# A change to a kernel

A Trainium2 kernel in raw Bass. Each change is traced through the code before it is run; then its result is given, and at the end why.

## The inputs

From the reference program:

~~~python
D_MODEL = 1024
BATCH = 1
SEQ = 256
DEPTH = 1
N_META = 16
POOL_WIDTH = D_MODEL // 2
POOL_WINDOWS = (2, 4, 8, 16)
POOL_GROUP = POOL_WIDTH // len(POOL_WINDOWS)
N_HEADS = 8
HEAD_DIM = 64
ATTN_WIDTH = N_HEADS * HEAD_DIM
Q_BLOCK = 128
RMS_EPS = 1e-6
IN_SIZES = (POOL_WIDTH, POOL_WIDTH, ATTN_WIDTH, ATTN_WIDTH, ATTN_WIDTH, ATTN_WIDTH, N_HEADS, D_MODEL, D_MODEL)
N_IN = 2 * POOL_WIDTH + 4 * ATTN_WIDTH + N_HEADS + 2 * D_MODEL
DEPTH_2 = 2
CHUNK = 64
EPS = 1e-6
N_A_LAYERS = DEPTH_2 // 2
N_B_LAYERS = DEPTH_2 - N_A_LAYERS
A_HEADS = 6
A_HEAD_DIM = 128
A_WIDTH = A_HEADS * A_HEAD_DIM
CONV_K = 4
B_HEADS = 6
QK_NOPE = 128
QK_ROPE = 64
V_HEAD = 128
Q_LORA = 256
KV_LORA = 256
B_WIDTH = B_HEADS * V_HEAD
ROPE_THETA = 10000.0
N_MEM = 256
MEM_HEADS = 4
MEM_HEAD_DIM = 64
MEM_WIDTH = MEM_HEADS * MEM_HEAD_DIM
D_FF = 2816
MIX_WIDTH = A_WIDTH + MEM_WIDTH
A_IN = 4 * A_WIDTH + 2 * A_HEADS + MEM_WIDTH
B_IN = Q_LORA + MEM_WIDTH
_drawn_inputs = setup_inputs
def setup_inputs(seed=0):
    out = dict(first_inputs(seed))
    for name, value in second_inputs(seed + 1).items():
        if name != "x":
            out[name + "_2"] = value
    return out
def setup_inputs(seed=0):
    import zlib
    import numpy as np
    out = dict(_drawn_inputs(seed))
    spreads = {}
    factors = {'norm_g': 4.756,
     'ffn1_norm_2': 4.481,
     'mix_norm_2': 3.507,
     'ffn2_norm_2': 5.605,
     'mem_norm_2': 8.0,
     'a_out_norm_2': 5.469,
     'b_q_norm_2': 8.0,
     'kv_in_norm_2': 8.0,
     'kv_lat_norm_2': 8.0,
     'final_norm_2': 2.814}
    for name, (base, spread) in spreads.items():
        noise = np.random.default_rng([zlib.crc32(name.encode()), seed]).standard_normal(out[name].shape)
        drawn = base * np.exp(spread * noise) if base else spread * noise
        out[name] = __import__('jax').numpy.asarray(drawn.astype(out[name].dtype))
    for name, factor in factors.items():
        out[name] = (out[name] * factor).astype(out[name].dtype)
    return out
~~~

## The kernel

This version passes the check below. Parts that the changes do not touch are left out, as marked.

~~~python
from contextlib import ExitStack
import numpy as np
import concourse.bass as bass
from concourse import mybir
F32 = mybir.dt.float32
F32R = mybir.dt.float32r
I32 = mybir.dt.int32
ALU = mybir.AluOpType
ACT = mybir.ActivationFunctionType
AX = mybir.AxisListType
P = 128
D = 1024
KC = D // P
SEQ = 256
META = 16
TOK = META + SEQ
FF = 2816
FT = FF // P
HEADS1, HD1 = 8, 64
DH, DK = 6, 128
# ... lines 21 to 41 left out
BLOCKS = [b for _, n, b in STREAM for _ in range(n)]
WHERE = [(name, i) for name, n, _ in STREAM for i in range(n)]
RAW = 4
# ... lines 45 to 63 left out
NORMS = [("in1", 8), ("mem", 8), ("end1", 8), ("ffn_a1", 8), ("mix_a", 8), ("ffn_a2", 8),
         ("kv", 8), ("kvlat", 2), ("mix_b", 8), ("ffn_b2", 8), ("end2", 8)]
NORM = {name: n for n, (name, _) in enumerate(NORMS)}
SQ0 = {name: sum(c for _, c in NORMS[:n]) for n, (name, _) in enumerate(NORMS)}
SPLITS = ["in1", "mem", "ffn_a1", "mix_a", "ffn_a2", "ffn_b1", "mix_b", "ffn_b2"]
XG0 = {name: 8 * n for n, name in enumerate(SPLITS)}
GAINS = ["in1", "end1", "mem", "ffn_a1", "mix_a", "ffn_a2", "kv", "ffn_b1", "mix_b", "ffn_b2", "end2"]
# ... lines 71 to 95 left out
FFN_FIRST = {"a1": 0, "a2": 0, "b1": 2, "b2": 0}
FFNS = ["a1", "a2", "b1", "b2"]
FFN_NORM = {"a1": "ffn_a1", "a2": "ffn_a2", "b1": "ffn_b1", "b2": "ffn_b2"}
FFN_THEN = {"a1": "mix_a", "a2": "kv", "b1": "mix_b", "b2": "end2"}
# ... lines 100 to 106 left out
def program(nc, dram, out):
    with ExitStack() as ctx:
        def place(name, at, shape, dtype=F32):
            return (nc.alloc_sbuf_tensor_at(name, list(shape), dtype, offset=at),
                    (at + int(np.prod(shape[1:])) * 4 + 31) // 32 * 32)
        x, at = place("x", (nc.sbuf_base + 31) // 32 * 32, [P, KC, SEQ])
        xg_hi, at = place("xg_hi", at, [P, KC, TOK], F32R)
        xg_lo, at = place("xg_lo", at, [P, KC, TOK], F32R)
        at_raw = at
        raw, at = place("raw", at, [P, RAW, 2, UNIT])
        w_hi, at = place("w_hi", at, [P, RING, UNIT], F32R)
        w_lo, at = place("w_lo", at, [P, RING, UNIT], F32R)
        acc, at = place("acc", at, [P, TOK])
        sq, at = place("sq", at, [P, 2, TOK])
        root, at = place("root", at, [P, TOK])
        rstd, at = place("rstd", at, [P, TOK])
        rstd_mem, at = place("rstd_mem", at, [P, SEQ])
        par, at = place("par", at, [P, N_PARAM])
        const, at = place("const", at, [P, N_CONST])
        mem_k, at = place("mem_k", at, [P, 2, 2, SEQ])
        mem_v, at = place("mem_v", at, [P, 2, 2, SEQ])
        cos, at = place("cos", at, [P, SEQ])
        sin, at = place("sin", at, [P, SEQ])
        small, at = place("small", at, [P, 96])
        ident_r, at = place("ident_r", at, [24, 24], F32R)
        free0 = at
        h_hi, at = place("h_hi", free0, [P, FT, SEQ], F32R)
        h_lo, at = place("h_lo", at, [P, FT, SEQ], F32R)
        mix_end = at
        gate_n, at = place("gate_n", at, [P, 2, SEQ])
        gate_s, at = place("gate_s", at, [P, 2, SEQ])
        hid, at_kv = place("hid", at, [P, 2, SEQ])
        xk_hi, at = place("xk_hi", at_kv, [P, KC, SEQ], F32R)
        xk_lo, at = place("xk_lo", at, [P, KC, SEQ], F32R)
        assert at <= nc.sbuf_usable_end
        c_kv, at = place("c_kv", free0 + 10 * 4 * SEQ, [P, 2, SEQ])
        c_hi, at = place("c_hi", at, [P, 2, SEQ], F32R)
        c_lo, at = place("c_lo", at, [P, 2, SEQ], F32R)
        rot_k, at = place("rot_k", at, [P, 2, SEQ])
        k_nope, at = place("k_nope", at_kv, [P, 6, SEQ])
        k_rope, at = place("k_rope", at, [P, 2, SEQ])
        v_mla, at = place("v_mla", at, [P, 2, 6 * P])
        assert at <= nc.sbuf_usable_end
        qz, at_k1 = place("qz", free0, [P, 8, SEQ])
        k1, at = place("k1", at_k1, [P, 4, TOK])
        v1, at = place("v1", at, [P, 2, 4, 192])
        v_meta, at = place("v_meta", at, [P, 512])
        v_turn, at = place("v_turn", at, [P, 64])
        s_meta, at = place("s_meta", at, [P, 2, P])
        pt1, at = place("pt1", at, [P, 640])
        z_attn, at_z = place("z_attn", at, [P, 4, SEQ])
        turns4, _ = place("turns4", at, [P, 4, SEQ])
        z_pool, at_u = place("z_pool", at_z, [P, 4, SEQ])
        u1, at = place("u1", at_u, [P, 4, TOK])
# ... lines 161 to 163 left out
        y1, at = place("y1", at_y, [P, 4, SEQ])
        assert at <= nc.sbuf_usable_end
        x0, at = place("x0", at_g, [P, KC, TOK])
        wf, at = place("wf", at, [P, 184])
        wf_hi, at = place("wf_hi", at, [P, 184], F32R)
        wf_lo, at = place("wf_lo", at, [P, 184], F32R)
        assert at <= at_m
        s1, at = place("s1", at_g, [P, 8, N_MASK1])
        pool_tmp, at = place("pool_tmp", at, [P, 2, TOK])
        assert at <= at_m
        cb, at = place("cb", at_m, [P, 8, TOK])
        bias, at = place("bias", at, [P, 2, N_MASK1])
        assert at <= nc.sbuf_usable_end
        lf, at = place("lf", at_z, [8, SEQ + META])
        lf2, at = place("lf2", at, [8, SEQ + META])
        c8, at = place("c8", at, [8, TOK])
        assert at <= at_u
        pos, at = place("pos", at_u, [P, SEQ], I32)
        ang, at = place("ang", at, [P, SEQ])
        turn, at = place("turn", at, [P, SEQ])
        assert at <= at_u + 4 * 4 * TOK
        pool_hi, at = place("pool_hi", free0, [P, 4, SEQ], F32R)
        pool_lo, at = place("pool_lo", at, [P, 4, SEQ], F32R)
        assert at <= at_k1
        y_hi, at = place("y_hi", at_u, [P, 8, SEQ], F32R)
        assert at <= at_g
        y_lo, at = place("y_lo", at_k1, [P, 8, SEQ], F32R)
        mem_hi, at = place("mem_hi", at_g, [P, KC, SEQ], F32R)
        mem_lo, at = place("mem_lo", at, [P, KC, SEQ], F32R)
        gated, at = place("gated", at_z, [P, 2, 512])
        merged, at = place("merged", at_y, [P, 2, SEQ])
        kqv, at = place("kqv", free0, [P, 18, SEQ])
        gate_a, at = place("gate_a", at, [P, DH, SEQ])
        qm_a, at_w = place("qm_a", at, [P, 2, SEQ])
        cx, at = place("cx", at_w, [P, 2, SEQ + 4])
        cy, at = place("cy", at, [P, 2, SEQ])
        csq, at_b = place("csq", at, [P, 4, SEQ])
        inv_x, at = place("inv_x", at_w, [P, 2, 512])
        inv_c, at = place("inv_c", at, [P, 2, 512])
        rhs1, at_l = place("rhs1", at_w, [P, DH, P])
        vn1, at_l = place("vn1", at_l, [P, DH, P])
        rows_lo, at_l = place("rows_lo", at_l, [24, SEQ], F32R)
        assert max(at, at_l) <= at_b
        ba, at_c = place("ba", at_b, [38, SEQ])
        rows_hi, _ = place("rows_hi", at_b, [24, SEQ], F32R)
        cols, at_s = place("cols", at_c, [P, 256])
        sp1, at = place("sp1", at_s, [38, SEQ])
        sp2, at = place("sp2", at, [38, SEQ])
        om_a, _ = place("om_a", at_s, [P, 2, SEQ])
        spread, at_d = place("spread", at, [P, DH, SEQ])
        p_a, at_p = place("p_a", at, [P, 2, 512])
        pt_a, at_p = place("pt_a", at_p, [P, 512])
        assert at_p <= at_d
        dec, at_n = place("dec", at_d, [P, DH, 2, SEQ])
        d_lo, at = place("d_lo", at_d, [P, 2 * DH, P])
        d_t, at = place("d_t", at, [P, 2 * DH, P])
        assert at <= at_n
        o_a, _ = place("o_a", at_d, [P, DH, SEQ])
        n_lo, at_a = place("n_lo", at_n, [P, 2 * DH, P])
        state, at = place("state", at_n, [P, DH, P])
        vn0, at = place("vn0", at, [P, DH, P])
        a_t, at = place("a_t", at_a, [P, 2 * DH, P])
        assert at <= nc.sbuf_usable_end
        wba, at = place("wba", at_a, [P, 394])
        wba_hi, at = place("wba_hi", at, [P, 394], F32R)
        wba_lo, at = place("wba_lo", at, [P, 394], F32R)
        assert at <= nc.sbuf_usable_end
        k_dec = [place(f"k_dec{i}", at_raw + (i * UNIT + KC * P) * 4, [P, 3, P])[0] for i in range(2)]
        cat_hi_a, at = place("cat_hi_a", free0, [P, 8, SEQ], F32R)
        cat_lo_a, at = place("cat_lo_a", at, [P, 8, SEQ], F32R)
        lat, at = place("lat", free0, [P, 2, SEQ])
        lat_hi, at = place("lat_hi", at, [P, 2, SEQ], F32R)
        lat_lo, at = place("lat_lo", at, [P, 2, SEQ], F32R)
        rot_s, at_s = place("rot_s", at, [P, 3, SEQ])
        qsq, _ = place("qsq", at, [P, 2, SEQ])
        cat_lo_b, at = place("cat_lo_b", at_s, [P, 8, SEQ], F32R)
        s_b, at = place("s_b", at, [P, 2, 512])
        pt_b, at = place("pt_b", at, [P, 512])
        qm_b, at = place("qm_b", at, [P, MEMH, SEQ])
        q_nope, at = place("q_nope", at, [P, 6, SEQ])
        q_rope, at = place("q_rope", at, [P, 3, SEQ])
        cat_hi_b, at = place("cat_hi_b", at, [P, 8, SEQ], F32R)
        assert at <= mix_end
        eps_c, one_c, half_c = small[:, 0:1], small[:, 1:2], small[:, 2:3]
        rc1, rcm = small[:, 4:7], small[:, 8:10]
        row_max, neg_max = small[:, 12:16], small[:, 16:20]
        row_sum, row_inv = small[:, 20:24], small[:, 24:28]
        q_var_c, q_scale, q_neg = small[:, 40:42], small[:, 42:44], small[:, 44:46]
        ba_col = cols[:, 0:76].rearrange("p (c r) -> p c r", c=2)
        b_col, g_col = ba_col[:, :, 0:6], ba_col[:, :, 32:38]
        sums = cols[:, 80:104].rearrange("p (c h) -> p c h", c=2)
        k_rate, k_root, kv_scale, k_neg, e_g, q_eps, o_sum = (
            cols[:, a:a + 12].rearrange("p (c h) -> p c h", c=2) for a in (104, 116, 128, 140, 152, 164, 208))
        g_last = cols[:, 184:190]
        o_inv = cols[:, 220:232]
        main = [ctx.enter_context(nc.psum_tensor(f"main{i}", [P, 512], F32)) for i in range(4)]
        side = [ctx.enter_context(nc.psum_tensor(f"side{i}", [P, 512], F32)) for i in range(4)]
        def sem(name):
            return ctx.enter_context(nc.semaphore(name))
        landed = [sem(f"landed{r}") for r in range(RAW)]
        hi_ready, lo_ready = sem("hi_ready"), sem("lo_ready")
        unit_used = sem("unit_used")
        evac = sem("evac")
        par_in, x_in, mem_in, pos_in, wf_in, wba_in, const_in, mask_in = (
            sem(n) for n in ("par_in", "x_in", "mem_in", "pos_in", "wf_in", "wba_in", "const_in", "mask_in"))
        x0_in = [sem("x0_in0"), sem("x0_in1")]
        sq_ready, acc_clear, acc_done = sem("sq_ready"), sem("acc_clear"), sem("acc_done")
        xh_ready, xg_ready = sem("xh_ready"), sem("xg_ready")
        qsq_ready, q_summed, q_var, q_scaled, cleared, pair_done, rope_cos = (
            sem(n) for n in ("qsq_ready", "q_summed", "q_var", "q_scaled", "cleared", "pair_done", "rope_cos"))
        xk_half, xk_ready = sem("xk_half"), sem("xk_ready")
        ss_ready, root_ready, rstd_ready = sem("ss_ready"), sem("root_ready"), sem("rstd_ready")
        dve_chain, act_chain, pool_chain = sem("dve_chain"), sem("act_chain"), sem("pool_chain")
        consts_set, ident_ready = sem("consts_set"), sem("ident_ready")
        small_hi, small_lo, extra_done = sem("small_hi"), sem("small_lo"), sem("extra_done")
        col_ready, col_copied = sem("col_ready"), sem("col_copied")
        f_ready, f_act, c_ready = sem("f_ready"), sem("f_act"), sem("c_ready")
# ... lines 281 to 316 left out
        def gain(name, m):
            return par[:, GAIN[name] + m:GAIN[name] + m + 1] if isinstance(m, int) else \
# ... lines 319 to 347 left out
        def _(sp):
            def load(s, off=0, step=None):
# ... lines 350 to 352 left out
                src = dram[name][i] if step is None else dram[name][step + i]
                sp.dma_start(raw[:, s % RAW, :, 0:BLOCKS[s] * P], src).then_inc(landed[s % RAW], 16)
            def load_all(name, n, first=0):
                s0 = FIRST_SLAB[name] + first
                turns = (n - first) // RAW if n - first >= 2 * RAW else 0
                if turns:
                    with sp.Fori(0, turns) as i:
                        for j in range(RAW):
                            load(s0 + j, i * (2 * RAW), i * RAW)
                for j in range(turns * RAW, n - first):
# ... lines 363 to 369 left out
            for name, n, _ in STREAM:
# ... lines 371 to 376 left out
        def _(act):
# ... lines 378 to 391 left out
            def slot(u, off=0):
                if u + RING < 2 * SLABS:
                    split_hi(u + RING, off)
            def square_free(c, off=0):
                if c >= 2:
                    act.wait_ge(acc_done, c - 1 + off)
            def square(src, n, c):
                act.activation(sq[:, c % 2, 0:n], src, ACT.Square).then_inc(sq_ready, 1)
            def scale_hi(dst, src, g):
                act.activation(dst, src, ACT.Copy, scale=g).then_inc(xh_ready, 1)
            def root_of(name, n, width=D):
                act.wait_ge(ss_ready, NORM[name] + 1)
                if NORM[name] > 0:
                    act.wait_ge(rstd_ready, NORM[name])
# ... lines 406 to 429 left out
            for k in range(KC):
                act.wait_ge(x0_in[k // (KC // 2)], 16)
                square_free(k)
                scale_hi(xg_hi[:, k, :], x0[:, k, :], gain("in1", k))
                square(x0[:, k, :], TOK, k)
# ... lines 435 to 443 left out
            for u in range(40):
# ... lines 445 to 492 left out
                if 28 <= u < 36:
                    if u == 28:
                        act.wait_ge(mem_in, 16)
                    square_free(SQ0["mem"] + u - 28)
                    square(mem_x[:, u - 28, :], SEQ, SQ0["mem"] + u - 28)
# ... lines 498 to 511 left out
            for m in range(KC):
                scale_hi(mem_hi[:, m, :], mem_x[:, m, :], gain("mem", m))
                act.wait_ge(evac, FIRST_TILE["out1"] + m + 1)
                square_free(SQ0["end1"] + m)
                square(x[:, m, :], SEQ, SQ0["end1"] + m)
                slot(first_unit("w_out1") + m)
            root_of("end1", SEQ)
            for j in range(KC):
                for k in chunks_of(j):
                    act.wait_ge(x_new, k + 1)
                    scale_hi(xg_hi[:, k, 0:SEQ], x[:, k, :], gain("ffn_a1", k))
                    square_free(SQ0["ffn_a1"] + k)
                    square(x[:, k, :], SEQ, SQ0["ffn_a1"] + k)
                slot(first_unit("w_memkv") + j)
            def residual(m, t, c, name, i, per):
                act.wait_ge(evac, t + m + 1 + i * per)
                row = m if isinstance(i, int) else i * per + m
                square_free(c + m, i * per)
# ... lines 530 to 534 left out
                square(x[:, row, :], SEQ, c + m)
            def ffn(which):
# ... lines 537 to 541 left out
                def up(t, i=0):
# ... lines 543 to 546 left out
                    row = t if isinstance(i, int) else i * 4 + t
                    act.wait_ge(hid_ready, f * FT + t + 1 + i * 4)
                    act.activation(h_hi[:, row, :], hid[:, t % 2, :], ACT.Copy).then_inc(h_hi_ready, 1)
                turns = (FT - first - 2) // 4
                with act.Fori(0, turns) as i:
                    for t in range(first, first + 4):
                        up(t, i)
                for t in range(first + 4 * turns, FT):
                    up(t)
                last = which == "b2"
                u0 = first_unit("w_down_" + which)
                if not last:
                    with act.Fori(0, 2) as i:
                        for m in range(4):
                            slot(u0 + 2 * m, i * 8)
                            residual(m, FIRST_TILE["down_" + which], SQ0[then], then, i, 4)
                            slot(u0 + 2 * m + 1, i * 8)
                else:
                    for m in range(KC):
                        slot(u0 + 2 * m)
                        residual(m, FIRST_TILE["down_" + which], SQ0[then], then, 0, 0)
                        slot(u0 + 2 * m + 1)
            def mix_out(name, then):
                for m in range(KC):
                    residual(m, FIRST_TILE[name], SQ0[then], then, 0, 0)
# ... lines 572 to 578 left out
            for t in range(26):
# ... lines 580 to 589 left out
                if 1 <= t <= 12:
# ... lines 591 to 593 left out
                    act.activation(csq[:, (t - 1) % 4, :], kqv[:, t - 1, :], ACT.Square).then_inc(csq_ready, 1)
# ... lines 595 to 662 left out
            def square_outputs(c):
                o_c = o_a[:, :, c * P:(c + 1) * P]
                if c == 0:
                    for j in range(2):
                        ins = act.activation(k_dec[j][:, :, :], o_c[:, 3 * j:3 * j + 3, :], ACT.Square)
                else:
                    ins = act.activation(rhs1[:, :, :], o_c, ACT.Square)
# ... lines 670 to 695 left out
            for j in range(2):
                act.wait_ge(evac, FIRST_TILE["lat"] + j + 1)
                square_free(SQ0["kvlat"] + j)
                square(c_kv[:, j, :], SEQ, SQ0["kvlat"] + j)
# ... lines 700 to 720 left out
            for j in range(2):
# ... lines 722 to 725 left out
                act.activation(qsq[:, j, :], lat[:, j, :], ACT.Square).then_inc(qsq_ready, 1)
            slot(u0 + 2)
            slot(u0 + 3)
            def cat_hi(k, done):
                act.wait_ge(heads_done, done)
                act.activation(cat_hi_b[:, k, :], side[2][:, SEQ:2 * SEQ], ACT.Copy).then_inc(cat_hi_ready, 1)
            r0, out0 = first_unit("w_qrope"), first_unit("w_out_b")
            slot(r0)
            exps(MEM_B)
            slot(r0 + 1)
            exps(MEM_B + 1)
            copy_pt(MEM_B)
            slot(r0 + 2)
            exps(MEM_B + 2)
            copy_pt(MEM_B + 1)
            slot(r0 + 3)
            exps(MEM_B + 3)
            cat_hi(6, MEM_B + 2)
            copy_pt(MEM_B + 2)
            act.wait_ge(q_scaled, 1)
            exps(MLA)
            copy_pt(MEM_B + 3)
            exps(MLA + 1)
            cat_hi(7, MEM_B + 4)
            copy_pt(MLA)
            for h in range(4):
                split_hi(out0 + 4 + h)
                exps(MLA + 2 + h)
                cat_hi(h, MLA + 1 + h)
                copy_pt(MLA + 1 + h)
            split_hi(out0 + 8)
            cat_hi(4, MLA + 5)
            copy_pt(MLA + 5)
            cat_hi(5, MLA + 6)
            split_hi(out0 + 9)
            def row_hi(m):
                act.wait_ge(evac, FIRST_TILE["out_b"] + m // 2 + 1)
                scale_hi(xg_hi[:, m, 0:SEQ], x[:, m, :], gain("ffn_b2", m))
            def row_square(m):
                square_free(SQ0["ffn_b2"] + m)
                square(x[:, m, :], SEQ, SQ0["ffn_b2"] + m)
            for m in range(KC):
                row_hi(m)
                if m >= 3:
                    row_square(m - 3)
            split_hi(out0 + 10)
            for m in range(5, KC):
                row_square(m)
            split_hi(out0 + 11)
            ffn("b2")
            root_of("end2", SEQ)
        @block.vector
        def _(dve):
            local = [0]
            def link(ins):
                local[0] += 1
                ins.then_inc(dve_chain, 1)
                dve.wait_ge(dve_chain, local[0])
            def low(dst, src, hi):
                return dve.tensor_tensor(dst, src, hi.bitcast(F32), ALU.subtract)
            def split_lo(u, off=0):
                s = u // 2
                n = BLOCKS[s] * P
                dve.wait_ge(hi_ready, u + 1 + off)
                low(w_lo[:, u % RING, 0:n], raw[:, s % RAW, u % 2, 0:n],
                    w_hi[:, u % RING, 0:n]).then_inc(lo_ready, 1)
            def slot(u, off=0):
                if u + RING - 1 < 2 * SLABS:
                    split_lo(u + RING - 1, off)
            def unit_done(u, off=0):
                dve.wait_ge(unit_used, u + 1 + off)
            def begin_norm(name):
                if NORM[name] > 0:
                    dve.wait_ge(ss_ready, NORM[name])
                dve.memset(acc[:, :], 0.0).then_inc(acc_clear, 1)
                dve.wait_ge(acc_clear, NORM[name] + 1)
            def add(n, c, off=0):
                dve.wait_ge(sq_ready, c + 1 + off)
                if c > 0:
                    dve.wait_ge(acc_done, c + off)
                dve.tensor_tensor(acc[:, 0:n], acc[:, 0:n], sq[:, c % 2, 0:n], ALU.add).then_inc(acc_done, 1)
# ... lines 807 to 810 left out
            def make_rstd(name, dst, n):
                dve.wait_ge(root_ready, NORM[name] + 1)
                dve.reciprocal(dst[:, 0:n], root[:, 0:n]).then_inc(rstd_ready, 1)
                dve.wait_ge(rstd_ready, NORM[name] + 1)
            def row_maxima(a):
# ... lines 816 to 818 left out
                if kind(a) == "forget":
                    dve.wait_ge(bias_ready, a + 1)
                    for t, (c, n) in enumerate(parts):
                        ins = dve.tensor_tensor_reduce(
                            out=buf[:, c:c + n], in0=score_bank(a)[:, c:c + n], in1=bias[:, a % 2, c:c + n],
                            scale=1.0, scalar=-3e38, op0=ALU.add, op1=ALU.max,
# ... lines 825 to 829 left out
                else:
                    dve.wait_ge(pt_ready, a)
                    mask = K_MASK2
                    for t, (c, n) in enumerate(parts):
                        ins = dve.tensor_tensor_reduce(
                            out=buf[:, c:c + n], in0=score_bank(a)[:, c:c + n], in1=const[:, mask + c:mask + c + n],
                            scale=1.0, scalar=-3e38, op0=ALU.add, op1=ALU.max,
# ... lines 837 to 861 left out
            for k in range(KC):
                dve.wait_ge(x0_in[k // (KC // 2)], 16)
                scale_lo(xg_lo[:, k, :], x0[:, k, :], gain("in1", k), xg_hi[:, k, :], k)
                add(TOK, k)
# ... lines 866 to 868 left out
            for u in range(2):
                split_lo(u)
# ... lines 871 to 875 left out
            dve.tensor_scalar(lf[:, :], lf[:, :], par[0:8, C_BF:C_BF + 1], None, ALU.add).then_inc(f_ready, 1)
            split_lo(2)
# ... lines 878 to 882 left out
            for u in range(40):
# ... lines 884 to 888 left out
                if u == 4:
# ... lines 890 to 893 left out
                    link(dve.tensor_tensor_scan(c8[:, 0:P], ones[0:8, :], lf[:, 0:P], 0.0, ALU.mult, ALU.add))
                    link(dve.tensor_tensor_scan(c8[:, P:2 * P], ones[0:8, :], lf[:, P:2 * P], c8[:, P - 1:P],
                                                ALU.mult, ALU.add))
                    link(dve.tensor_tensor_scan(c8[:, 2 * P:TOK], ones[0:8, 0:TOK - 2 * P], lf[:, 2 * P:TOK],
                                                c8[:, 2 * P - 1:2 * P], ALU.mult, ALU.add))
# ... lines 899 to 950 left out
                if 29 <= u < 37:
                    if u == 29:
                        begin_norm("mem")
                    add(SEQ, SQ0["mem"] + u - 29)
# ... lines 955 to 967 left out
            for m in range(KC):
# ... lines 969 to 974 left out
                dve.tensor_tensor(merged[:, m % 2, :], gated[:, m % 2, 0:SEQ], gated[:, m % 2, SEQ:2 * SEQ],
                                  ALU.add).then_inc(sum_done, 1)
# ... lines 977 to 985 left out
            for m in range(KC):
                scale_lo(mem_lo[:, m, :], mem_x[:, m, :], gain("mem", m), mem_hi[:, m, :], XG0["mem"] + m)
                unit_done(first_unit("w_out1") + m)
                dve.tensor_tensor(x[:, m, :], main[(t0 + m) % 4][:, 0:SEQ], x[:, m, :], ALU.add).then_inc(evac, 1)
                if m < KC - 1:
                    slot(first_unit("w_out1") + m)
                add(SEQ, SQ0["end1"] + m)
# ... lines 993 to 997 left out
            def split_x(j):
                dve.wait_ge(x_new, j + 1)
                scale_lo(xg_lo[:, j, 0:SEQ], x[:, j, :], gain("ffn_a1", j), xg_hi[:, j, 0:SEQ], XG0["ffn_a1"] + j)
                add(SEQ, SQ0["ffn_a1"] + j)
# ... lines 1002 to 1010 left out
                    unit_done(first_unit("w_memkv") + j)
                    taken(mem_k[:, layer, part, :], t0 + j, rstd_mem[:, :]).then_inc(evac, 1)
                elif part == 3:
                    unit_done(first_unit("w_memkv") + j)
                    for i in range(2):
                        dve.tensor_scalar(mem_v[:, layer, i, :], main[(t0 + j - 1 + i) % 4][:, 0:SEQ],
                                          rcm[:, i:i + 1], None, ALU.mult).then_inc(evac, 1)
                slot(first_unit("w_memkv") + j)
                for k in chunks_of(j):
                    split_x(k)
            def residual(m, t, name, alpha, i, per, between=None):
                row = m if isinstance(i, int) else i * per + m
                off = 0 if isinstance(i, int) else i * per
                xm = x[:, row, :]
                dve.scalar_tensor_tensor(xm, main[(t + m) % 4][:, 0:SEQ], alpha, xm, ALU.mult, ALU.add).then_inc(evac, 1)
                if between:
                    between()
                if name != "end2":
                    split = "ffn_b1" if name == "kv" else name
                    dve.wait_ge(evac, t + m + 1 + off)
                    scale_lo(xg_lo[:, row, 0:SEQ], xm, gain(split, row), xg_hi[:, row, 0:SEQ],
                             XG0[split] + m, off)
                if name == "kv":
                    dve.wait_ge(xk_half, m + 1 + off)
                    dve.scalar_tensor_tensor(xk_lo[:, row, :], xm, gain("kv", row), xk_hi[:, row, :].bitcast(F32),
                                             ALU.mult, ALU.subtract).then_inc(xk_ready, 1)
                add(SEQ, SQ0[name] + m, off)
            def ffn(which):
                f, first = FFNS.index(which), FFN_FIRST[which]
                u0, t0 = first_unit("w_gu_" + which) - 2 * first, FIRST_TILE["gu_" + which] - 2 * first
                then = FFN_THEN[which]
                if which != "b1":
                    make_rstd(FFN_NORM[which], rstd, SEQ)
                def hidden(t, i=0):
                    tt = t if isinstance(i, int) else i * 4 + t
# ... lines 1046 to 1052 stand in the diff
                    dve.wait_ge(evac, t0 + 2 * t + 2 + i * 8)
                    dve.tensor_tensor(hid[:, t % 2, :], hid[:, t % 2, :], gate_s[:, t % 2, :], ALU.mult)\
                       .then_inc(hid_ready, 1)
                    slot(u0 + 2 * t + 1, i * 8)
                    dve.wait_ge(hid_ready, n + 1 + b)
# ... lines 1058 to 1064 stand in the diff
                    hidden(t)
                begin_norm(then)
                u0, t0 = first_unit("w_down_" + which), FIRST_TILE["down_" + which]
                def down(m, i=0):
                    slot(u0 + 2 * m, i * 8)
                    unit_done(u0 + 2 * m + 1, i * 8)
                    residual(m, t0, then, 0.5, i, 4)
                    slot(u0 + 2 * m + 1, i * 8)
                if which == "b2":
                    for m in range(KC):
                        down(m)
                else:
                    with dve.Fori(0, 2) as i:
                        for m in range(4):
                            down(m, i)
            def mix_out(name, then):
                u0 = first_unit("w_" + name)
                begin_norm(then)
                for m in range(KC):
                    unit_done(u0 + m)
                    split = lambda: slot(u0 + m)
                    residual(m, FIRST_TILE[name], then, 1.0, 0, 0, split if m < KC - 1 else None)
                slot(u0 + KC - 1)
            ffn("a1")
            u0 = first_unit("w_in_a")
            make_rstd("mix_a", rstd, SEQ)
            link(dve.memset(cx[:, :, 0:3], 0.0))
            dve.wait_ge(small_hi, 2)
            low(wba_lo[:, :], wba[:, :], wba_hi[:, :]).then_inc(small_lo, 1)
            def grams(h):
                bank = gram_bank(h)
                dve.wait_ge(decay_ready, h + 1)
                dve.wait_ge(gram, h + 1)
                for c in range(2):
                    dve.scalar_tensor_tensor(n_lo[:, 2 * h + c, :], bank[:, c * P:(c + 1) * P], k_rate[:, c, h:h + 1],
# ... lines 1100 to 1102 left out
            def convolve(t, taps):
                for j in taps:
                    ins = dve.scalar_tensor_tensor(cy[:, t % 2, :], cx[:, t % 2, j:j + SEQ],
                                                   par[:, C_CONV + 4 * t + j:C_CONV + 4 * t + j + 1],
                                                   cy[:, t % 2, :], ALU.mult, ALU.add)
# ... lines 1108 to 1113 left out
            for t in range(26):
                if t == 3:
# ... lines 1116 to 1118 left out
                    dve.tensor_scalar(sp1[32:38, :], ba[32:38, :], par[32:38, C_DT:C_DT + 1], None, ALU.add)\
# ... lines 1120 to 1135 left out
                if t == 7:
                    dve.wait_ge(ba_act, 3)
                    soft = sp1[32:38, :]
                    link(dve.scalar_tensor_tensor(soft, soft, 0.0, sp2[32:38, :], ALU.max, ALU.add))
                    link(dve.tensor_scalar(soft, soft, small[32:38, 30:31], -1.0, ALU.mult, ALU.mult))
                    for c in (0, P):
                        ins = dve.tensor_tensor_scan(ba[32:38, c:c + P], ones[32:38, :], sp1[32:38, c:c + P], 0.0,
                                                     ALU.mult, ALU.add)
# ... lines 1144 to 1152 left out
                if t == 17:
                    dve.wait_ge(csum, 12)
                    dve.wait_ge(col_act, 1)
                    dve.tensor_scalar(sums, side[3][:, 0:24].rearrange("p (c h) -> p c h", c=2), EPS, None, ALU.add)\
# ... lines 1157 to 1198 left out
            for j in range(2):
                dve.wait_ge(rec_pe, 7 + j)
                for h in range(3 * j, 3 * j + 3):
                    dve.scalar_tensor_tensor(rhs1[:, h, :], main[2 + j][:, (h - 3 * j) * P:(h - 3 * j + 1) * P],
                                             k_neg[:, 1, h:h + 1], kqv[:, 12 + h, P:SEQ], ALU.mult, ALU.add)\
# ... lines 1204 to 1212 left out
            dve.scalar_tensor_tensor(o_sum, side[3][:, 0:12].rearrange("p (c h) -> p c h", c=2), 1.0 / DK, q_eps,
                                     ALU.mult, ALU.add).then_inc(og_dve, 1)
# ... lines 1215 to 1239 left out
            for j in range(2):
# ... lines 1241 to 1243 left out
                add(SEQ, SQ0["kvlat"] + j)
# ... lines 1245 to 1250 left out
            for t, tile in enumerate((FIRST_TILE["gu_b0"], FIRST_TILE["gu_b0_up"])):
# ... lines 1252 to 1268 left out
                if t == 0:
# ... lines 1270 to 1276 left out
                    for i, half in enumerate((slice(0, 64), slice(64, P))):
                        ins = dve.tensor_tensor(k_rope[half, i, :], rot_k[half, 0, :], rot_k[half, 1, :], ALU.add)
# ... lines 1279 to 1310 left out
            dve.tensor_scalar(q_var_c, side[2][:, 0:2], 1.0 / (256 * SCALE["mla"] ** 2), EPS / SCALE["mla"] ** 2,
                              ALU.mult, ALU.add).then_inc(q_var, 1)
# ... lines 1313 to 1325 left out
            r0, out0 = first_unit("w_qrope"), first_unit("w_out_b")
            split_lo(r0 + 3)
# ... lines 1328 to 1332 left out
            split_lo(out0)
# ... lines 1334 to 1345 left out
            split_lo(out0 + 1)
# ... lines 1347 to 1349 left out
            split_lo(out0 + 2)
            normalise(MLA)
            row_maxima(MLA + 1)
            cat_lo(7, 6)
            for h in range(4):
                split_lo(out0 + 3 + h)
                normalise(MLA + 1 + h)
                row_maxima(MLA + 2 + h)
                cat_lo(h, 7 + h)
            normalise(MLA + 5)
            split_lo(out0 + 7)
            cat_lo(4, 11)
            split_lo(out0 + 8)
            cat_lo(5, 12)
            begin_norm("ffn_b2")
            split_lo(out0 + 9)
            t0 = FIRST_TILE["out_b"]
            def pair_add(j):
                if j % 2 == 0:
                    dve.wait_ge(pair_done, j // 2 + 1)
                else:
                    unit_done(out0 + 6 + j // 2)
                pair = x[:, 2 * j:2 * j + 2, :]
                dve.tensor_tensor(pair, main[(t0 + j) % 4][:, :].rearrange("p (m n) -> p m n", m=2), pair,
                                  ALU.add).then_inc(evac, 1)
            def pair_lo(j):
                dve.wait_ge(evac, t0 + j + 1)
                for m in (2 * j, 2 * j + 1):
                    scale_lo(xg_lo[:, m, 0:SEQ], x[:, m, :], gain("ffn_b2", m), xg_hi[:, m, 0:SEQ], XG0["ffn_b2"] + m)
            pair_add(0)
            pair_add(1)
            pair_lo(0)
            pair_add(2)
            pair_lo(1)
            pair_add(3)
# ... lines 1385 to 1390 stand in the diff
                dve.scalar_tensor_tensor(x[:, m, :], x[:, m, :], gain("end2", m), rstd[:, 0:SEQ], ALU.mult, ALU.mult)\
                   .then_inc(out_ready, 1)
        @block.gpsimd
        def _(gp):
            done = 0
            def link(ins):
                nonlocal done
                done += 1
                ins.then_inc(pool_chain, 1)
                gp.wait_ge(pool_chain, done)
            gp.memset(qz[:, :, :], 0.0).then_inc(q_cleared, 1)
            gp.memset(v1[:, :, :, 64:P], 0.0).then_inc(v_cleared, 1)
            gp.wait_ge(par_in, 16)
            gp.wait_ge(pos_in, 16)
            angle, turns, part_of = turns4[:, 1, :], turns4[:, 2, :], turns4[:, 3, :]
            link(gp.tensor_copy(turns4[:, 0, :], pos[:, :]))
            link(gp.tensor_scalar(angle, turns4[:, 0, :], par[:, C_INV:C_INV + 1], None, ALU.mult))
            for dst, quarter in ((ang, 0.25), (turn, 0.0)):
                link(gp.tensor_scalar(turns, angle, 1.0 / TWO_PI, quarter, ALU.mult, ALU.add))
                link(gp.tensor_scalar(turns, turns, ROUNDER, None, ALU.add))
                link(gp.tensor_scalar(turns, turns, -ROUNDER, None, ALU.add))
                src = angle
                for part in TWO_PI_PARTS:
                    link(gp.tensor_scalar(part_of, turns, part, None, ALU.mult))
                    link(gp.tensor_tensor(dst[:, :], src, part_of, ALU.subtract))
                    src = dst[:, :]
                link(gp.tensor_scalar(dst[:, :], dst[:, :], quarter * TWO_PI, PI_DOWN, ALU.add, ALU.min))
                gp.tensor_scalar(dst[:, :], dst[:, :], -PI_DOWN, None, ALU.max).then_inc(ang_ready, 1)
            def pool(g):
                gp.wait_ge(evac, FIRST_TILE["in1"] + 15 + g + 1)
                src = u1[:, g, :]
                for level in range(g + 1):
                    back = 2 ** level
                    first = 2 * back - 1
                    dst = pool_tmp[:, level % 2, :]
                    link(gp.tensor_tensor(dst[:, first:TOK], src[:, first:TOK], src[:, first - back:TOK - back],
                                          ALU.add))
# ... lines 1428 to 1431 left out
            def add_bias(a):
                if a >= 2:
                    gp.wait_ge(rowmax_ready, a - 1)
                for t, (c, n) in enumerate(((0, 144), (144, 272))):
                    ins = gp.tensor_tensor(bias[:, a % 2, c:c + n], const[:, K_MASK1 + c:K_MASK1 + c + n],
                                           cb[:, a, 0:n], ALU.add)
# ... lines 1438 to 1460 left out
            for h in range(DH):
# ... lines 1462 to 1466 left out
                link(gp.tensor_tensor(dec[:, h, 1, :].rearrange("p (c n) -> p c n", c=2),
                                      dec[:, h, 0, :].rearrange("p (c n) -> p c n", c=2),
                                      const[:, K_CAUS:K_CAUS + P].unsqueeze(1).to_broadcast([P, 2, P]), ALU.add))
                gp.tensor_scalar(dec[:, h, 0, :], dec[:, h, 0, :], 0.0, None, ALU.max).then_inc(diff_ready, 1)
            gp.wait_ge(consts_set, 3)
            gp.wait_ge(sums_ready, 1)
            half = half_c.to_broadcast([P, 12]).rearrange("p (c h) -> p c h", c=2)
            gp.tensor_tensor(k_root, sums[:, :, 0:6], half, ALU.pow).then_inc(root_done, 1)
            gp.wait_ge(late_ready, 1)
            gp.wait_ge(gram, DH)
            q_late = kqv[:, 6:12, P:SEQ]
            gp.tensor_tensor(q_late, q_late, spread[:, :, P:SEQ], ALU.mult)
            for s in range(21):
                level, g = s // 3, s % 3
                if s < 3:
                    gp.wait_ge(n_ready, 2 * g + 2)
                if 2 <= s < 5:
                    gp.wait_ge(d_dve, s - 1)
                elif s >= 5:
                    gp.wait_ge(x_ready, s - 4)
                mask = const[:, K_LEV + level * P:K_LEV + (level + 1) * P]
                gp.tensor_tensor(inv_c[:, s % 2, :].rearrange("p (n i) -> p n i", n=4), n_lo[:, 4 * g:4 * g + 4, :],
                                 mask.unsqueeze(1).to_broadcast([P, 4, P]), ALU.mult).then_inc(c_masked, 1)
            gp.wait_ge(og_dve, 1)
            gp.tensor_tensor(o_inv.rearrange("p (c h) -> p c h", c=2), o_sum, half, ALU.pow).then_inc(o_root_done, 1)
            gp.wait_ge(evac, FIRST_TILE["krope"] + 1)
            gp.memset(k_rope[64:P, 0, :], 0.0).then_inc(cleared, 1)
            gp.memset(k_rope[0:64, 1, :], 0.0).then_inc(cleared, 1)
            gp.wait_ge(evac, FIRST_TILE["in_b"] + 1)
            gp.memset(qm_b[64:P, :, :].rearrange("p (g i) n -> p g i n", i=2)[:, :, 0, :], 0.0).then_inc(cleared, 1)
            gp.memset(qm_b[0:64, :, :].rearrange("p (g i) n -> p g i n", i=2)[:, :, 1, :], 0.0).then_inc(cleared, 1)
            gp.wait_ge(cleared, 4)
            gp.wait_ge(q_var, 1)
            gp.tensor_tensor(q_scale, q_var_c, half_c.to_broadcast([P, 2]), ALU.pow).then_inc(q_scaled, 1)
            gp.wait_ge(extra_done, 6)
            gp.tensor_tensor(q_rope[:, :, :], q_rope[:, :, :], cos[:, :].unsqueeze(1).to_broadcast([P, 3, SEQ]),
                             ALU.mult).then_inc(rope_cos, 1)
# ... lines 1504 to 1516 stand in the diff
                if t >= 4:
                    pe.wait_ge(evac, t - 3 + off)
                return main[t % 4]
            def triple(dst, a_hi, a_lo, b_hi, b_lo, first, last):
                pe.matmul(dst, a_hi, b_hi, start=first, stop=False)
                pe.matmul(dst, a_lo, b_hi, start=False, stop=False)
                return pe.matmul(dst, a_hi, b_lo, start=False, stop=last)
            def unit_begin(u, off=0):
                pe.wait_ge(lo_ready, u + 1 + off)
            def unit_end(ins):
                ins.then_inc(unit_used, 1)
            def project(u, dst, hi, lo, off=0, first=None, ready=xg_ready):
                unit_begin(u, off)
                for k in range(KC):
                    if first is not None:
                        pe.wait_ge(ready, first + k + 1)
                    ins = triple(dst, piece(w_hi, u, k), piece(w_lo, u, k), hi[:, k], lo[:, k], k == 0, k == KC - 1)
                unit_end(ins)
            xs_hi, xs_lo = xg_hi[:, :, 0:SEQ], xg_lo[:, :, 0:SEQ]
            def norm_sum(name, n=SEQ):
                pe.wait_ge(acc_done, SQ0[name] + dict(NORMS)[name])
                if NORM[name] > 0:
                    pe.wait_ge(root_ready, NORM[name])
                pe.matmul(side[3][:, 0:n], ones, acc[:, 0:n], start=True, stop=True).then_inc(ss_ready, 1)
            def scores(a):
                last = a - 2 if a >= MEM_A else a - 1
                if a == MEM_A:
                    pe.wait_ge(turn_copied, 18)
                if a == MEM_B:
                    pe.wait_ge(cleared, 4)
                if a == MEM_B + 1:
                    pe.wait_ge(root_ready, NORM["mix_b"] + 1)
                if last >= 0 and kind(last).startswith("mem"):
                    pe.wait_ge(exp_ready, 2 * last + 2)
                elif last >= 0:
                    pe.wait_ge(rowmax_ready, last + 1)
                which, (_, *parts) = kind(a), score_parts(a)
# ... lines 1554 to 1572 left out
            def turn_probs(a):
# ... lines 1574 to 1577 left out
                for key, keys, first, bank, col, _ in key_blocks(a):
# ... lines 1579 to 1583 left out
            def outputs(a):
# ... lines 1585 to 1597 left out
                for n, (key, keys, first, _, _, col) in enumerate(blocks):
# ... lines 1599 to 1607 left out
            def forget_outputs(a):
# ... lines 1609 to 1611 left out
                for n, (_, _, first, _, _, col) in enumerate(key_blocks(a)):
# ... lines 1613 to 1709 left out
                bank = bank_of(t0 + m)
                unit_begin(u0 + m)
                for k in range(KC):
                    if m == 0:
                        pe.wait_ge(merged_split, k + 1)
                    ins = triple(bank[:, 0:SEQ], piece(w_hi, u0 + m, k), piece(w_lo, u0 + m, k),
                                 xs_hi[:, k], xs_lo[:, k], k == 0, k == KC - 1)
                unit_end(ins)
            pe.wait_ge(rstd_ready, NORM["mem"] + 1)
            for i in range(2):
                ins = pe.matmul(side[0][:, 4 + i:5 + i], rstd_mem[:, i * P:(i + 1) * P], ident[:, 0:1],
                                start=True, stop=True)
            ins.then_inc(col_ready, 1)
            t0, u0 = FIRST_TILE["memkv"], first_unit("w_memkv")
            for layer in range(2):
                for j in range(2):
                    t = t0 + 4 * layer + j
                    project(u0 + 4 * layer + j, bank_of(t)[:, 0:SEQ], mem_hi, mem_lo, 0,
                            XG0["mem"] if t == t0 else None)
                    if t == t0:
                        norm_sum("end1")
                t = t0 + 4 * layer + 2
                banks = [bank_of(t + i) for i in range(2)]
                for j in range(2):
                    u = u0 + 4 * layer + 2 + j
                    unit_begin(u)
                    for i, bank in enumerate(banks):
                        for kk in range(4):
                            k, tok = 4 * j + kk, slice(i * P, (i + 1) * P)
                            ins = triple(bank[:, 0:SEQ], mem_hi[:, k, tok], mem_lo[:, k, tok],
                                         piece(w_hi, u, 2 * kk, 2), piece(w_lo, u, 2 * kk, 2), k == 0, k == KC - 1)
                    unit_end(ins)
            def ffn(which):
                f, u0, t0 = FFNS.index(which), first_unit("w_gu_" + which), FIRST_TILE["gu_" + which]
                def turn(i, first=None):
# ... lines 1745 to 1751 stand in the diff
                with pe.Fori(0 if which == "b1" else 1, (FT - FFN_FIRST[which]) // 2) as i:
                    turn(i)
                u0, t0 = first_unit("w_down_" + which), FIRST_TILE["down_" + which]
                with pe.Fori(0, 2) as i:
                    for m in range(4):
                        bank = bank_of(t0 + m, i * 4)
                        for j in range(2):
                            u = u0 + 2 * m + j
                            pe.wait_ge(h_ready, f * FT + FT // 2 * (j + 1))
                            unit_begin(u, i * 8)
                            for b in range(FT // 2):
                                k = j * (FT // 2) + b
                                ins = triple(bank[:, 0:SEQ], piece(w_hi, u, b), piece(w_lo, u, b),
                                             h_hi[:, k, :], h_lo[:, k, :], k == 0, k == FT - 1)
                            unit_end(ins)
            def mix_out(name, hi, lo, ready):
                order = sorted(range(KC), key=lambda k: ready[k])
                for m in range(KC):
                    u, bank = first_unit("w_" + name) + m, bank_of(FIRST_TILE[name] + m)
                    unit_begin(u)
                    for n, k in enumerate(order):
                        if m == 0:
                            pe.wait_ge(cat_ready, ready[k])
                        ins = triple(bank[:, 0:SEQ], piece(w_hi, u, k), piece(w_lo, u, k), hi[:, k], lo[:, k],
                                     n == 0, n == KC - 1)
                    unit_end(ins)
            ffn("a1")
            u0 = first_unit("w_in_a")
            chunks = (slice(0, P), slice(P, SEQ))
            for t in range(26):
                project(u0 + t, bank_of(in_tile(t))[:, 0:SEQ], xs_hi, xs_lo, 0, XG0["mix_a"] if t == 0 else None)
                if t == 0:
                    norm_sum("mix_a")
                if t == 2:
                    bank = bank_of(BA_TILE)
# ... lines 1787 to 1792 left out
                if 4 <= t < 16:
                    if t == 4:
                        pe.wait_ge(root_ready, NORM["mix_a"] + 1)
# ... lines 1796 to 2002 left out
            out0 = first_unit("w_out_b")
# ... lines 2004 to 2012 left out
            def out_row(n, half):
                if half == 0:
                    unit_begin(out0 + n)
                    pe.wait_ge(cat_ready, 5 + n)
                for m in range(4 * half, 4 * half + 4):
                    if n == 0 and m % 2 == 0:
                        bank_of(FIRST_TILE["out_b"] + m // 2)
                    ins = out_block(out0 + n, m, OUT_ROWS[n], m)
                if half == 1:
                    unit_end(ins)
            def out_pair(j, k):
                if j % 2 == 0 and k == OUT_LAST[0]:
                    unit_begin(out0 + 6 + j // 2)
                pe.wait_ge(cat_ready, 7 + k)
                for m in (2 * j, 2 * j + 1):
                    ins = out_block(out0 + 6 + j // 2, 2 * (m % 4) + OUT_LAST.index(k), k, m)
# ... lines 2029 to 2075 left out
            ffn("b2")
# ... lines 2077 to 2112 left out
def _layout(v):
# ... lines 2114 to 2128 left out
    for which, gu, down in (("a1", v["ffn1_w_gu_2"][0], v["ffn1_w_down_2"][0]),
                            ("a2", v["ffn2_w_gu_2"][0], v["ffn2_w_down_2"][0]),
                            ("b1", v["ffn1_w_gu_2"][1], v["ffn1_w_down_2"][1]),
                            ("b2", v["ffn2_w_gu_2"][1], v["ffn2_w_down_2"][1])):
# ... lines 2133 to 2168 left out
    gains = {"in1": v["norm_g"][0], "end1": v["final_norm_g"], "mem": v["mem_norm_2"], "ffn_a1": v["ffn1_norm_2"][0],
             "mix_a": v["mix_norm_2"][0], "ffn_a2": v["ffn2_norm_2"][0], "kv": v["kv_in_norm_2"],
             "ffn_b1": v["ffn1_norm_2"][1], "mix_b": v["mix_norm_2"][1], "ffn_b2": v["ffn2_norm_2"][1],
# ... lines 2172 to 2177 left out
        first = (768, 0, 1536)[t // 6] + t % 6 * P
# ... lines 2179 to 2210 left out
~~~

## The check

Each version is built for the chip and then run in the instruction-level simulator with its race detector on. The run must end, and the outputs must be finite and agree with the reference within bounds. A version can fail by a data race, a semaphore race, a deadlock, NaN or inf, wrong values, a read of memory that it has not written, or a refusal by the build. The simulator fills memory that was never written with NaN and refuses most reads of bytes that still belong to an earlier tile. The race detector takes semaphore waits and drains, with what follows from them, as order. Queue order serves between TensorE's matmuls and transposes, except in the row-tile case below; on another engine it does not order a compute instruction's write after an earlier compute instruction's read, whatever the distance. It also counts as data races, when nothing orders them, two engines on one PSUM bank and 32-partition quadrant, reads included; two matmuls from different row tiles of one tiling mode into one bank and quadrant; and two Pool instructions in which different Q7 cores both read or both write the same 16 partitions, the cores being counted from each operand's start partition. A wait on an engine's compute instruction covers its earlier compute instructions. Most reads of SBUF or PSUM bytes last written under another tensor's name are refused, padding included.

## Change 1, to the kernel above

~~~diff
--- before.py
+++ after.py
@@ -1046,7 +1046,8 @@
                     n, b = f * FT + t, 0 if isinstance(i, int) else i * 4
                     unit_done(u0 + 2 * t, i * 8)
                     taken(gate_n[:, t % 2, :], t0 + 2 * t, rstd[:, 0:SEQ]).then_inc(evac, 1)
-                    slot(u0 + 2 * t, i * 8)
+                    if not (which == "b2" and t == 0 and isinstance(i, int)):
+                        slot(u0 + 2 * t, i * 8)
                     unit_done(u0 + 2 * t + 1, i * 8)
                     taken(hid[:, t % 2, :], t0 + 2 * t + 1, rstd[:, 0:SEQ]).then_inc(evac, 1)
                     dve.wait_ge(silu_ready, n + 1 + b)
@@ -1058,7 +1059,10 @@
                     dve.wait_ge(h_hi_ready, n + 1 + b)
                     low(h_lo[:, tt, :], hid[:, t % 2, :], h_hi[:, tt, :]).then_inc(h_ready, 1)
                 turns = (FT - first - 2) // 4
-                with dve.Fori(0, turns) as i:
+                if which == "b2":
+                    for t in range(4):
+                        hidden(t)
+                with dve.Fori(1 if which == "b2" else 0, turns) as i:
                     for t in range(first, first + 4):
                         hidden(t, i)
                 for t in range(first + 4 * turns, FT):
@@ -1385,6 +1389,9 @@
             pair_lo(2)
             pair_lo(3)
             split_lo(out0 + 10)
+            for m in range(KC):
+                add(SEQ, SQ0["ffn_b2"] + m)
+            split_lo(out0 + 11)
             ffn("b2")
             make_rstd("end2", rstd, SEQ)
             for m in range(KC):
@@ -1504,13 +1511,6 @@
             gp.wait_ge(evac, FIRST_TILE["qrot"] + 3)
             gp.wait_ge(rope_cos, 1)
             gp.tensor_tensor(q_rope[:, :, :], q_rope[:, :, :], rot_s[:, :, :], ALU.add).then_inc(rope_ready, 1)
-            for m in range(KC):
-                c = SQ0["ffn_b2"] + m
-                if m == 0:
-                    gp.wait_ge(acc_clear, NORM["ffn_b2"] + 1)
-                gp.wait_ge(sq_ready, c + 1)
-                gp.wait_ge(acc_done, c)
-                gp.tensor_tensor(acc[:, 0:SEQ], acc[:, 0:SEQ], sq[:, c % 2, 0:SEQ], ALU.add).then_inc(acc_done, 1)
         @block.tensor
         def _(pe):
             def bank_of(t, off=0):
@@ -1745,7 +1745,7 @@
                     for j in range(4):
                         project(u0 + j, bank_of(t0 + j, i * 4)[:, 0:SEQ], xs_hi, xs_lo, i * 4,
                                 first if j == 0 else None)
-                        if first is not None and j == 0:
+                        if first is not None and j == (1 if which == "b2" else 0):
                             norm_sum(FFN_NORM[which])
                 if which != "b1":
                     turn(0, XG0["ffn_" + which])
~~~

### Trace

1. The diff, hunk by hunk.
   - Hunk 1 (`hidden`, vector): for `b2`, `t == 0`, integer `i`, it skips `slot(u0 + 2 * t, i * 8)`. It touches the `w_lo` ring, `hi_ready` and `lo_ready`.
   - Hunk 2 (`ffn`, vector): for `b2`, turn 0 becomes four static calls and `dve.Fori` starts at 1.
   - Hunk 3 (vector, before `ffn("b2")`): after `split_lo(out0 + 10)` come eight `add(SEQ, SQ0["ffn_b2"] + m)` and `split_lo(out0 + 11)`. It touches `acc`, `sq`, `acc_done` and `sq_ready`.
   - Hunk 4 (gpsimd): the eight adds into `acc` go, with their waits on `acc_clear`, `sq_ready` and `acc_done`.
   - Hunk 5 (tensor): for `b2`, `norm_sum` comes after the second projection of turn 0, not the first. It touches `side[3]` and `ss_ready`.

2. Hunk 1, the ring. `pe` uses `unit_begin(out0 + n)` for the row units and `out0 + 6 + j // 2`, with j from 0 to 3, for the pairs, so the out_b units appear to end at out0+7 and `u0` of `b2` is out0+8. The skipped `slot(u0)` splits `u0 + RING - 1`. `act` has `split_hi` up to out0+11 before its own `ffn("b2")`. With RING = 4 the skipped split is exactly out0+11, which hunk 3 issues. The definition of RING is left out, but the counts fit. No unit is dropped or split twice.

3. Is the earlier write to `w_lo` for unit out0+11 safe against the readers of out0+7, which shares its place? `pair_add(3)` takes the else branch, `unit_done(out0 + 6 + j // 2)` with j = 3, so the vector queue has waited for unit out0+7 before it reaches the split. That wait covers it.

4. Hunk 2, indices. FT = 22 and first = 0, so turns = (22 - 0 - 2)//4 = 5. Static t = 0..3 with i = 0 gives tt = 0..3, b = 0 and offset 0. The Fori then gives i = 1..4: rows 4..19. The tail is `range(20, 22)`. All 22 rows occur once, and the increments to `evac`, `hid_ready` and `h_ready` keep their number and order.

5. Hunk 5. `norm_sum` waits for `acc_done >= SQ0 + 8`, then increments `ss_ready`. `make_rstd` waits on `root_ready`, which follows it. The second projection needs unit u0+1 = out0+9, whose `split_lo` stands before the pair adds. Nothing in it needs `rstd`, since `taken` comes later and two of four banks suffice. No cycle is formed here.

6. Hunks 3 and 4, values. The running base from NORMS is: in1 0, mem 8, end1 16, ffn_a1 24, mix_a 32, ffn_a2 40, kv 48, kvlat 56, mix_b 58, ffn_b2 66, end2 74. So `acc_done` stands at 66 before the first add of this norm; `add` waits `acc_done >= c` and the removed Pool code did the same. `begin_norm("ffn_b2")` clears `acc` on the vector engine and waits for `acc_clear`, so the lost Pool wait on it is replaced. The new operands, SBUF fp32 on VectorE, are the usual ones of `add`.

7. Does moving the adds behind other vector waits block their supplier? The squares come from `act`:
   - `row_square(m)` calls `square_free(66 + m)`, which is `act.wait_ge(acc_done, c - 1 + off)`, that is `acc_done >= 65 + m`.
   - The loop is `row_hi(m)` followed, for m >= 3, by `row_square(m - 3)`.
   - Trip m = 3: `row_square(0)` needs 65 and passes at 66.
   - Trip m = 4: `row_square(1)` needs 66 and passes.
   - Trip m = 5: `row_hi(5)`, then `row_square(2)` needs 67, which means that the first add must be complete.
   - Trips m = 6 and 7, with `row_hi(6)`, `row_hi(7)`, and then `split_hi(out0 + 10)` come only after that.

8. The vector queue after `pair_add(3)` runs `pair_lo(2)`, `pair_lo(3)`, `split_lo(out0 + 10)`, and only then `add(SEQ, 66)`. `pair_lo(3)` reads `xg_hi` rows 6 and 7, which `row_hi(6)` and `row_hi(7)` write; the wait inside `scale_lo` is left out, so the finding does not have to rest on it. `split_lo(out0 + 10)` is printed: `dve.wait_ge(hi_ready, u + 1 + off)` with u = out0+10. The increment it needs belongs to `split_hi(out0 + 10)`, which `act` issues after the whole `row_hi` loop, `row_square(2)` to `row_square(4)` included.

9. Can another engine raise `acc_done` to 67? The only printed writers are `add` on vector and the Pool block that hunk 4 removes. Earlier, Pool performed add 66 on its own queue, independently of the vector queue. Now the cycle is closed: `act` at `row_square(2)` waits for `acc_done` 67; the add that brings it stands behind `split_lo(out0 + 10)`; that waits for `hi_ready` from `split_hi(out0 + 10)`; and that stands behind `row_square(2)` on `act`.

10. Could `act` have issued that split earlier? Its printed sequence has `split_hi(out0 + 8)`, `split_hi(out0 + 9)`, then `row_hi`/`row_square`, then `split_hi(out0 + 10)`. The lines from `def row_hi` to `split_hi(out0 + 11)` stand in full. A sequencer does not step past its own unmet wait, and the vector and scalar queues are strict FIFO by the Trainium skill (PSUM page). The cycle is therefore not escaped by timing.

11. Weighing. Ring, indices, accumulator order and the moved `norm_sum` hold. The cycle between vector and scalar is certain on every schedule, since it depends on counts alone, and nothing printed suggests an earlier race. The expected end is a stall in the out_b stage, with `act` at its third square of `ffn_b2` and the vector engine waiting for `act`.

Verdict before the run: it deadlocks (chance of passing: 3 in 100).

### Result

The version deadlocked.

~~~text
DeadlockException: Deadlock detected!
simulate(): machine quiescent with 25 timeline(s) still parked — deadlock:
  core 0 I-11871: parked on SemWait { wait: SyncWait { sync_type: semaphore, id: 122, ant_name: Some("xg_ready"), wait_mode: sem_ge_imm, wait_value: Some(63), wait_reg: None }, receive_overhead_ns: 29 }
  core 0 I-12424: parked on SemWait { wait: SyncWait { sync_type: semaphore, id: 96, ant_name: Some("barrier_Pool_Activation_PE_DVE_SP_gather"), wait_mode: sem_ge_imm, wait_value: Some(4), wait_reg: None }, receive_overhead_ns: 8 }
  core 0 I-12468: parked on SemWait { wait: SyncWait { sync_type: semaphore, id: 105, ant_name: Some("lo_ready"), wait_mode: sem_ge_reg, wait_value: None, wait_reg: Some("SP_tmp_659") }, receive_overhead_ns: 0 }
  core 0 I-2735: parked on SemWait { wait: SyncWait { sync_type: semaphore, id: 120, ant_name: Some("acc_done"), wait_mode: sem_ge_imm, wait_value: Some(67), wait_reg: None }, receive_overhead_ns: 8 }
[cut]
~~~

## Trying a fix

Steps 7 to 9 found it. The `xg_ready` wait for 63, which is 56 + 6 + 1, shows row 6 missing, so `pair_lo(3)` likely stalls in `scale_lo` before the split. Adds 0 and 1 must precede `pair_lo(3)`, and add 2 must precede `split_lo(out0 + 10)`.

~~~diff
--- before.py
+++ after.py
@@ -1388,7 +1388,9 @@
             pair_add(3)
             pair_lo(2)
+            for m in range(3):
+                add(SEQ, SQ0["ffn_b2"] + m)
             pair_lo(3)
             split_lo(out0 + 10)
-            for m in range(KC):
+            for m in range(3, KC):
                 add(SEQ, SQ0["ffn_b2"] + m)
             split_lo(out0 + 11)
~~~

Adds 0 to 2 raise `acc_done` to 69, which admits `row_square(2)` to `row_square(4)` and then `split_hi(out0 + 10)`. Their squares need only evacuations issued before them and, for square 2, add 0. The other five adds follow the split as `act` does, and the total stays 74. The remaining risk is a left-out wait in `scale_lo`, `split_hi` or the start of `ffn` that the first deadlock hid, which seems small. Chance of passing: 88 in 100.

The patched version passed the check.

The pass confirms the order of the adds. It does not test whether `pair_lo(3)` stalled first; the "must" for adds 0 and 1 rests on the left-out wait of `scale_lo`. The forecast's "follow the split as `act` does" is loose: `act` issues squares 3 and 4 before `split_hi(out0 + 10)`, and only squares 5 to 7 after it. The patch cures the fault and keeps every hunk. It was not run on a chip.

## Why change 1 failed

The rule that decides is queue order plus unmet waits: two engines that each wait for something behind the other's unmet wait never move. It comes from the code and from the strict FIFO that the Trainium skill gives for the scalar and vector engines. Before the change, Pool made these adds on its own queue, so each waited for its own square and the add before it, not for work that scalar issues after that square. A chip would hang too (not run).

The trace in hindsight. The forecast was right, and steps 7 to 9 decided it. Step 8 set `pair_lo(3)` aside because the wait in `scale_lo` is left out and closed the cycle on `split_lo(out0 + 10)`. Vector likely stopped one step earlier; the printed split alone would close the same cycle. Step 2 rested on RING, whose definition is left out. The patched version passed with the ring, the turn indices and the moved `norm_sum` as the change left them, which agrees with steps 2 to 5.

To carry over. When accumulation moves from a separate engine into a queue that also waits on the producer, run the buffer-reuse count forward: with two `sq` buffers, the third square needs the first add, which must not stand behind the producer's later work.
